# A change to a kernel

A Trainium2 kernel in raw Bass. Each change is traced through the code before it is run; then its result is given, and at the end why.

## The inputs

From the reference program:

~~~python
D_MODEL = 1024
BATCH = 1
SEQ = 1024
DEPTH = 1
CTX_LEN = 256
GRID_W = 64
GLA_HEADS = 4
GLA_DK = 128
GLA_DV = 256
GLA_KW = GLA_HEADS * GLA_DK
GLA_VW = GLA_HEADS * GLA_DV
GATE_RANK = 16
GATE_NORM = 16.0
CHUNK = 64
ROPE_BASE = 10000.0
POOL_WINDOWS = (2, 4, 8, 16)
POOL_GROUPS = 4
POOL_W = D_MODEL
POOL_GW = POOL_W // POOL_GROUPS
EPS = 1e-6
IN_SPLITS = (GLA_KW, GLA_KW, GLA_VW, GLA_VW, GATE_RANK, GATE_RANK, POOL_W, POOL_W, D_MODEL, D_MODEL)
D_IN = 2 * GLA_KW + 2 * GLA_VW + 2 * GATE_RANK + 2 * POOL_W + 2 * D_MODEL
HEAD_DIM = 64
N_HEADS = D_MODEL // HEAD_DIM
N_FOX_HEADS = N_HEADS // 2
N_SB_HEADS = N_HEADS - N_FOX_HEADS
FOX_WIDTH = N_FOX_HEADS * HEAD_DIM
SB_WIDTH = N_SB_HEADS * HEAD_DIM
MIX_WIDTH = FOX_WIDTH + SB_WIDTH
IN_COLS = 3 * FOX_WIDTH + N_FOX_HEADS + 3 * SB_WIDTH
D_FF = ((8 * D_MODEL // 3 + 127) // 128) * 128
CONV_WIDTH = 3
BLOCK_Q = 128
_drawn_inputs = setup_inputs
def setup_inputs(seed=0):
    out = dict(first_inputs(seed))
    for name, value in second_inputs(seed + 1).items():
        if name != "x":
            out[name + "_2"] = value
    return out
def setup_inputs(seed=0):
    import zlib
    import numpy as np
    out = dict(_drawn_inputs(seed))
    spreads = {}
    factors = {'b_mod': 3.776, 'conv_b_2': 5.013}
    for name, (base, spread) in spreads.items():
        noise = np.random.default_rng([zlib.crc32(name.encode()), seed]).standard_normal(out[name].shape)
        drawn = base * np.exp(spread * noise) if base else spread * noise
        out[name] = __import__('jax').numpy.asarray(drawn.astype(out[name].dtype))
    for name, factor in factors.items():
        out[name] = (out[name] * factor).astype(out[name].dtype)
    return out
~~~

## The kernel

This version passes the check below. Parts that the changes do not touch are left out, as marked.

~~~python
import numpy as np
import concourse.bass as bass
from concourse import mybir
F32 = mybir.dt.float32
F32R = mybir.dt.float32r
BF16 = mybir.dt.bfloat16
U8 = mybir.dt.uint8
U16 = mybir.dt.uint16
ALU = mybir.AluOpType
ACT = mybir.ActivationFunctionType
AX = mybir.AxisListType
P = 128
D = 1024
KT = D // P
T = 1024
TT = T // P
TC = 256
NB = 512
EPS = 1e-6
HEADS, DK, DV = 4, 128, 256
# ... lines 21 to 23 left out
CH = 128
# ... lines 25 to 33 left out
HD = 64
# ... lines 35 to 37 left out
DFF = 2816
FT = DFF // P
# ... lines 40 to 59 left out
GLA_JOBS = 10
# ... lines 61 to 67 left out
J_FFN = J_OUT2 + KT
# ... lines 69 to 71 left out
        self.known, self.at, self.n, self.loop, self.sems = known, {}, {}, {}, {}
# ... lines 73 to 76 left out
    def mark(self, engine, name, ins, turn=None):
        ins.then_inc(self.sems[engine], 1)
        self.n[engine] += 1
        key = (engine, name) if turn is None else (engine, name, turn)
        assert key not in self.at, key
        self.at[key] = (self.n[engine], self.loop.get(engine))
        return ins
    def value(self, engine, name, turn=None):
# ... lines 85 to 88 left out
        if (engine, name) not in table:
# ... lines 90 to 94 left out
        before, per = self.known.get(loop, (0, 1))
        return before + (n - before) + turn * per
    def wait(self, eng, engine, name, turn=None):
        if type(turn) is int and turn < 0:
            return
        eng.wait_ge(self.sems[engine], self.value(engine, name, turn))
    def wait_last(self, eng, engine, names, turn=None):
        self.wait(eng, engine, max(names, key=lambda name: self.value(engine, name, 0)), turn)
# ... lines 103 to 107 left out
        self.before = self.n[engine]
# ... lines 109 to 111 left out
        self.at[self.loop[engine]] = (self.before, per)
# ... lines 113 to 115 left out
def program(nc, a, out, known):
    base = (nc.sbuf_base + 511) // 512 * 512
    KB = 1024
    END = 229344 - base
    def sb(name, off, shape, dt=F32):
        return nc.alloc_sbuf_tensor_at(name, shape, dt, offset=base + off)[tuple(slice(None) for _ in shape)]
    H = [sb("H_hi", 0, [P, KT, T], F32R), sb("H_lo", 32 * KB, [P, KT, T], F32R)]
# ... lines 123 to 128 left out
    ident = sb("ident", C0 + 1152, [P, P])
# ... lines 130 to 138 left out
    W0 = C0 + 4608
# ... lines 140 to 144 left out
    G = [nc.alloc_psum_tensor(f"G{s}", [P, 2 * NB], F32)[:, :] for s in range(2)]
    S2 = nc.alloc_psum_tensor("S2", [P, 2 * NB], F32)[:, :]
    U2 = nc.alloc_psum_tensor("U2", [P, 2 * NB], F32)[:, :]
# ... lines 148 to 154 left out
    sem = nc.alloc_semaphore
    w_landed = [sem("w_landed0"), sem("w_landed1")]
    w_hi_made, w_ready, gemm_done = sem("w_hi_made"), sem("w_ready"), sem("gemm_done")
    S = Steps(known)
    S.start(nc, ("pe", "act", "dve", "pool"))
    engines = {"pe": nc.tensor, "act": nc.scalar, "dve": nc.vector, "pool": nc.gpsimd}
    def passes(slot, mov, tiles, dst, n_cols=T, late=None):
        return products((w_hi[:, slot], w_lo[:, slot]), mov, tiles, dst, n_cols, late)
    def products(weights, mov, tiles, dst, n_cols, late=None):
        (whi, wlo), (hi, lo) = weights, mov
# ... lines 165 to 188 left out
        dst, src = w_hi[:, slot, 0:kt, :], w_raw[:, slot, 0:kt, :]
# ... lines 190 to 201 left out
    def settle(eng, turn=None):
# ... lines 203 to 217 left out
        at = o = (o + step - 1) // step * step
# ... lines 219 to 237 left out
    rstd = take("x_rstd", [P, TT])
# ... lines 239 to 274 left out
    SLOTS = len(pre_w)
# ... lines 276 to 284 left out
        at = GLA_JOBS * (n - 1) if n < 5 else GLA_JOBS * ((n - 5) // 2) + 2 + (n - 5) % 2
# ... lines 286 to 296 left out
        hi, raw = pre_w[j % SLOTS][0][:, 0:kt, :], pre_raw[j % SLOTS][:, 0:kt, :]
# ... lines 298 to 309 left out
        (hi, lo), raw = (t[:, 0:kt, :] for t in pre_w[j % SLOTS]), pre_raw[j % SLOTS][:, 0:kt, :]
# ... lines 311 to 337 left out
    with nc.Block() as block:
# ... lines 339 to 662 left out
            def do(name, ins):
                S.mark("dve", name, ins)
                S.wait(v, "dve", name)
# ... lines 666 to 1171 left out
        def _(v):
            def me(name, h):
                S.wait(v, "dve", name, h)
# ... lines 1175 to 1257 left out
            for h in range(HEADS):
# ... lines 1259 to 1266 left out
                for d in range(2):
                    for i in range(4):
                        S.wait(v, "pe", f"updates {d}{i}", h)
                        for n in range(2):
# ... lines 1271 to 1273 left out
                            to = c + 1 if d == 0 else c - 1
# ... lines 1275 to 1305 left out
        X2 = take("x2", [P, KT, T])
        gs, bs = take("tiles_in", [P, 2, T]), take("tiles_made", [P, 2, T])
# ... lines 1308 to 1325 left out
        def low_parts(j0, first, pairs, kt=KT):
# ... lines 1327 to 1337 left out
        def low_part(eng, parts, k):
            return eng.tensor_tensor(parts[1][:, k, :], parts[1][:, k, :].bitcast(F32), parts[0][:, k, :].bitcast(F32), ALU.subtract)
# ... lines 1340 to 1431 left out
            def do(name, ins):
                S.mark("dve", name, ins)
                return name
            def me(name, turn=None):
                S.wait(v, "dve", name, turn)
# ... lines 1437 to 1472 left out
        TILES, STEPS, SHIFT = 2 * TT, 2 * TT * 2 * HEADS, 2
# ... lines 1474 to 1542 left out
        for half in range(2):
# ... lines 1544 to 1548 left out
        def over_features(dst, src):
            for n in range(2):
                mm = nc.tensor.matmul(dst[n], ones, src[:, n * NB:(n + 1) * NB], start=True, stop=True)
            return mm
        def halves_of(pair):
            return [pair[:, 0:NB], pair[:, NB:2 * NB]]
        def blocks_of(bank, w):
            return bank[:, 0:w * P].rearrange("p (b t) -> p b t", t=P)
        def own_rows(hh):
            return slice(HD * hh, HD * hh + HD)
        def other_rows(hh):
# ... lines 1560 to 1566 stand in the diff
            return par[:, R0["fn"] + k:R0["fn"] + k + 1]
        def read_of(k):
# ... lines 1569 to 1575 stand in the diff
        AREA = W0 + 64 * KB
        s0 = J_FFN % 2
# ... lines 1578 to 1584 left out
        summed = {"S1": sb("up_sum_1", hole(0, 6), [P, PAIRS_OF, P]), "S2": sb("up_sum_2", hole(1, 6), [P, PAIRS_OF, P])}
        summed |= {n: sb(f"up_sum_{n}", SLOT_AT[n][1], [P, PAIRS_OF, P]) for n in ("S3", "S4")}
        up_raw = [sb("up_raw0", 64 * KB, [P, 2, KT, P]), sb("up_raw1", AREA + 32 * KB, [P, 2, KT, P])]
        first_product = sb("first_product", AREA + 48 * KB, [P, NB])
        u2, u3 = sb("sum_u2", AREA, [P, NB]), sb("sum_u3", AREA + 2 * KB, [P, NB])
        un = sb("up_normed", AREA + 8 * KB, [P, 2, T])
# ... lines 1591 to 1596 stand in the diff
        def raw_loaded(eng, p):
            eng.wait_ge(raw_landed[p % 2], 32 * (p // 2) + 32)
        def slab_free(eng, p, name):
            if p:
                S.wait(eng, "pe", f"product {name}", p - 1)
            elif name in ("S2", "S1"):
                eng.wait_ge(gemm_done, J_FFN - 1)
            elif name in ("S3", "22"):
                eng.wait_ge(gemm_done, J_FFN)
        def slab_source(p, name):
            return summed[name] if name[0] == "S" else raw_part(p, name)
        def slab_high(eng, p, name):
            slab_free(eng, p, name)
            if name[0] == "S":
                S.wait(eng, "pool", f"made {name}", p)
            else:
                raw_loaded(eng, p)
            S.mark("act", f"high {name}", eng.activation(slot_hi[name], slab_source(p, name), ACT.Copy), p)
# ... lines 1615 to 1618 left out
        OUT_ORDER = (0, 2, 4, 6, 1, 3, 5, 7)
        EARLY_PAIRS = [(G[1], G[0], U2)[k % 3] for k in range(KT)]
        LATE_PAIRS = [(U2, G[1], G[0])[i % 3] for i in range(KT - 2)] + [G[1], U2]
# ... lines 1622 to 1636 left out
        def late_made(eng, i):
            if i % 2:
                eng.wait_ge(gemm_done, J_OUT2 + HEADS + i // 2 + 1)
            else:
                S.wait(eng, "pe", "out2 late", i)
# ... lines 1642 to 1698 left out
        def _(pe):
# ... lines 1700 to 1724 left out
            def piece(q, p):
                h, part = divmod(p, 3)
# ... lines 1727 to 1735 left out
                cols = slice(half * NB, half * NB + NB)
# ... lines 1737 to 1745 left out
            def scores(g):
# ... lines 1747 to 1759 left out
                for b in range((w + NB - 1) // NB):
                    cols = slice(b * NB, min(w, (b + 1) * NB))
# ... lines 1762 to 1774 left out
            def values(g):
                _, hh, tt = tile_of(g)
                r, at = g // TILES, g % 4 * HD
# ... lines 1778 to 1830 left out
            def parts(w_at, tiles, pair, lows=None):
# ... lines 1832 to 1877 left out
        def _(act):
# ... lines 1879 to 2005 left out
            S.wait(act, "pe", "sb spread")
# ... lines 2007 to 2010 left out
            S.wait(act, "pe", "fox spread")
# ... lines 2012 to 2014 left out
            for m in range(2, HEADS):
                parts_high(m)
# ... lines 2017 to 2057 stand in the diff
                S.mark("dve", name, ins, turn)
                return name
            def me(name, turn=None):
                S.wait(v, "dve", name, turn)
# ... lines 2062 to 2072 left out
            def diagonals(name, dst, rstd):
# ... lines 2074 to 2090 left out
            def evac(q, h):
# ... lines 2092 to 2104 left out
                cols = slice(half * NB, half * NB + NB)
# ... lines 2106 to 2133 left out
                    do("first", v.tensor_tensor_reduce(out=p, in0=(masked_sums if mask_in_sums(g) else fsum[hh])[:, 0:w], in1=Z[g % 2][:, 0:w], scale=1.0, scalar=1e30,
                                                       op0=ALU.add, op1=ALU.min, accum_out=mn[:, g % 2, :]), g)
# ... lines 2136 to 2140 left out
                    do("first", v.tensor_tensor_scan(left[:, T - w:T][:, ::-1], n_[:, 0:w][:, ::-1], n_[:, 0:w], 1.0, ALU.mult, ALU.bypass), g)
# ... lines 2142 to 2211 left out
            for k in range(KT):
# ... lines 2213 to 2215 left out
                if k == 0:
                    S.wait(v, "act", "sb spread")
# ... lines 2218 to 2225 left out
            do("out2 zero", v.memset(S2, 0.0))
            me("out2 zero")
# ... lines 2228 to 2271 stand in the diff
        LAST_F = FFN_GROUPS[LAST][1] - 1
        LAST_FT = FFN_GROUPS[LAST][0]
        ROWS = range(LAST_F + 1)
        AHEAD = 3
# ... lines 2276 to 2282 stand in the diff
        yr = [sb("y_rows0", W0 + 12 * KB, [P, D]), sb("y_rows1", W0 + 16 * KB, [P, D])]
        xr = [sb("x_rows0", W0 + 20 * KB, [P, D]), sb("x_rows1", W0 + 24 * KB, [P, D])]
        orow = [sb("out_rows0", W0 + 40 * KB, [P, D]), sb("out_rows1", W0 + 44 * KB, [P, D])]
        squared = sb("rows_squared", W0 + 48 * KB, [P, 2, NB])
        rows_landed, fin_landed = [sem(f"down_rows_landed{f}") for f in ROWS], sem("final_row_landed")
        tile_landed, x3_landed = [sem(f"act_landed{k}") for k in range(KT)], [sem(f"x3_landed{k}") for k in range(KT)]
# ... lines 2289 to 2295 left out
        row_raw = [sb(f"row_raw{f}", at[1], [P, D]) for f, at in enumerate(ROW_AT)]
        BANK = [G[1][:, 0:NB], G[1][:, NB:T], G[0][:, 0:NB], G[0][:, NB:T]]
# ... lines 2298 to 2304 stand in the diff
            if name in ("12", "S4"):
                return H[x][:, 2 * j + 1, tokens[0 if name == "12" else 1]]
# ... lines 2307 to 2309 left out
        def group_tile(jj):
            g, k = divmod(jj, KT)
            return (H, A)[g % 2], KT * g + k
# ... lines 2313 to 2315 left out
        def _(sp):
# ... lines 2317 to 2325 left out
            def store_act(p):
                S.wait(sp, "dve", "act made", p)
                sp.dma_start(act_d[p], made[:, p % 2, :]).then_inc(act_stored[p % 2], 16)
            def load_tile(t):
                (_, low), f = group_tile(t)
                act_in_memory(sp, f)
                sp.dma_start(low[:, t % KT, :].bitcast(F32), act_d[f]).then_inc(tile_landed[t % KT], 16)
# ... lines 2333 to 2346 left out
            S.wait(sp, "pe", "product 12", END_P)
            for t in range(6):
                load_tile(t)
            S.wait(sp, "pool", "low S1", END_P)
            load_tile(6)
            load_tile(7)
            store_act(END_P - 1)
            def load_x3(k):
# ... lines 2355 to 2373 stand in the diff
                        load_row(f)
                    for f in ROWS:
                        load_tile(2 * KT + f)
            sp.wait_ge(gemm_done, J_DOWN + DOWN_JOBS)
# ... lines 2378 to 2387 left out
        def _(g_):
            def made_sum(p, name, first, second, op):
                if name in ("S3", "S4"):
                    slab_free(g_, p, name)
                else:
                    S.wait(g_, "pool", f"low {name}", p - 1)
                S.mark("pool", f"made {name}", g_.tensor_tensor(summed[name], first, second, op), p)
# ... lines 2395 to 2419 stand in the diff
                low(p, "S4")
                low(p, "12")
# ... lines 2422 to 2443 stand in the diff
                    row_low(jj - KT - 2)
            row_low(4)
            row_low(5)
        @block.tensor
# ... lines 2448 to 2455 stand in the diff
                    for w, x in ((slot_hi, 0), (slot_hi, 1), (slot_lo, 0)):
# ... lines 2457 to 2492 stand in the diff
                product(p, "S2")
                S.wait(pe, "dve", "value sum", p - 1)
                product(p, "S1")
                S.wait(pe, "dve", "u2", p)
                product(p, "S3")
                S.wait(pe, "dve", "gate first", p)
                product(p, "22")
            def down(jj, freed):
                j = J_DOWN + jj
                parts, _ = group_tile(jj)
                pe.wait_ge(w_ready, j + 1)
                S.wait(pe, *freed)
                slot, dst = j % 2, G[(j + 1) % 2]
# ... lines 2506 to 2512 stand in the diff
                                           start=k == 0 and w is w_hi and m is parts[0], stop=k == KT - 1 and w is w_lo)
                mm.then_inc(gemm_done, 1)
# ... lines 2515 to 2545 left out
            for t in range(AHEAD + 1, TT):
# ... lines 2547 to 2551 left out
                else:
                    rows(t, ROWS[:3], [0])
                    turned(t)
                    rows(t, ROWS[3:], [0])
# ... lines 2556 to 2563 stand in the diff
                S.mark("act", "first product", act.activation(first_product, bank_of(p, 0), ACT.Copy), p)
            def tap(p, m):
                S.wait(act, "dve", ("gate half", "value half")[m], p)
                S.wait(act, "dve", "act made", p - 1)
                if m == 0:
                    S.wait(act, "act", "silu", p - 1)
                elif p == 0:
                    S.wait(act, "act", "rstd copied")
                k = p + m * FT
                S.mark("act", f"tap {m}", act.activation(y[m], un[:, m, :], ACT.Identity, bias=conv_col(0, k), scale=conv_col(3, k)), p)
            def silu(p):
                S.wait(act, "dve", "conv 0", p)
                S.wait(act, "dve", "act made", p - 1)
                S.mark("act", "silu", act.activation(silu_g, y[0], ACT.Silu), p)
            def tile_high(t):
                parts, _ = group_tile(t)
                act.wait_ge(tile_landed[t % KT], 16 * (t // KT) + 16)
                S.mark("act", "tile hi", act.activation(parts[0][:, t % KT, :], parts[1][:, t % KT, :].bitcast(F32), ACT.Copy), t)
            def down_high(jj):
                j = J_DOWN + jj
                split_hi(act, j, j % 2, j // 2 + 1)
# ... lines 2585 to 2634 stand in the diff
                    tile_high(KT + jj - 2)
# ... lines 2636 to 2647 left out
            for t in range(TT):
# ... lines 2649 to 2658 left out
                S.wait(act, "dve", f"rstd {t}")
                S.mark("act", f"staged {t}", act.activation(orow[t % 2][:, halves[0]], orow[t % 2][:, halves[0]], ACT.Identity, scale=rN[:, t:t + 1]))
        @block.vector
        def _(v):
            def do(name, ins, turn=None):
                S.mark("dve", name, ins, turn)
# ... lines 2665 to 2713 stand in the diff
                me("u3", p)
                S.wait(v, "act", "tap 1", p - 1)
                do("value first", v.tensor_tensor(un[:, 1, tokens[1]], u3, bank_of(p, 3), ALU.subtract), p)
            def value_first(p):
                S.wait(v, "pe", "product 22", p)
                do("value sum", v.tensor_tensor(un[:, 1, tokens[0]], u3, bank_of(p, 0), ALU.add), p)
                me("value sum", p)
                me("value first", p)
                do("value half", v.tensor_tensor(un[:, 1, :], un[:, 1, :], rt, ALU.mult), p)
            def conv(p, m):
                S.wait(v, "act", f"tap {m}", p)
                k, x, dst = p + m * FT, un[:, m, :], y[m]
                do(f"near {m}", v.scalar_tensor_tensor(dst[:, 1:T], x[:, 0:T - 1], conv_col(2, k), dst[:, 1:T], ALU.mult, ALU.add), p)
                me(f"near {m}", p)
                do(f"conv {m}", v.scalar_tensor_tensor(dst[:, 2:T], x[:, 0:T - 2], conv_col(1, k), dst[:, 2:T], ALU.mult, ALU.add), p)
            def product_made(p):
                S.wait(v, "act", "silu", p)
                me("conv 1", p)
# ... lines 2732 to 2753 stand in the diff
                value_first(p)
            gate_first(END_P)
            conv(END_P - 1, 1)
# ... lines 2757 to 2771 stand in the diff
                if jj < KT:
                    v.wait_ge(x3_landed[k], 16)
                v.wait_ge(gemm_done, J_DOWN + jj + 1)
# ... lines 2775 to 2800 left out
def slabs(w, cols, r0=0, kt=KT):
# ... lines 2802 to 2838 left out
    half = np.array([1, 2, 4, 8])[:, None]
# ... lines 2840 to 2862 left out
    _, steps = write_down({})
    nc, _ = write_down(steps)
    return run(nc, [arrays], core_ids=[0]).results[0]["out"]
~~~

## The check

Each version is built for the chip and then run in the instruction-level simulator with its race detector on. The run must end, and the outputs must be finite and agree with the reference within bounds. A version can fail by a data race, a semaphore race, a deadlock, NaN or inf, wrong values, a read of memory that it has not written, or a refusal by the build. The simulator fills memory that was never written with NaN and refuses most reads of bytes that still belong to an earlier tile. The race detector takes semaphore waits and drains, with what follows from them, as order. Queue order serves between TensorE's matmuls and transposes, except in the row-tile case below; on another engine it does not order a compute instruction's write after an earlier compute instruction's read, whatever the distance. It also counts as data races, when nothing orders them, two engines on one PSUM bank and 32-partition quadrant, reads included; two matmuls from different row tiles of one tiling mode into one bank and quadrant; and two Pool instructions in which different Q7 cores both read or both write the same 16 partitions, the cores being counted from each operand's start partition. A wait on an engine's compute instruction covers its earlier compute instructions. Most reads of SBUF or PSUM bytes last written under another tensor's name are refused, padding included.

## Change 1, to the kernel above

~~~diff
--- before.py
+++ after.py
@@ -1560,7 +1560,7 @@
             return own_rows(1 - hh)
         tokens = (slice(0, NB), slice(NB, T))
         x3_d, act_d = scratch("x3_d", (KT, P, T)), scratch("act_d", (FT, P, T))
-        x3_stored, raw_landed = [sem("x3_stored0"), sem("x3_stored1")], [sem("up_landed0"), sem("up_landed1")]
+        x3_stored, raw_landed = [sem(f"x3_stored{k}") for k in range(KT)], [sem("up_landed0"), sem("up_landed1")]
         act_stored = [sem("act_stored0"), sem("act_stored1")]
         PAIRS_OF = KT // 2
         def ffn_gain(k):
@@ -1569,7 +1569,7 @@
             return tokens[0] if k % 2 == 0 else slice(0, T)
         T_raw = sb("sums_raw", W0 + 32 * KB, [P, 4, PAIRS_OF, NB])
         T_hi, T_lo = sb("sums_hi", W0, [P, 4, PAIRS_OF, NB], F32R), sb("sums_lo", W0 + 32 * KB, [P, 4, PAIRS_OF, NB], F32R)
-        x_last = sb("x_last_scaled", W0 + 8 * KB, [P, 2, NB])
+        TERM_AT = (3, 2, 0, 1)
         def hole(x, k):
             return (32 * x + 4 * k + 2) * KB
         SPAN = 2 * KB
@@ -1591,6 +1591,11 @@
         silu_g = sb("silu_gate", AREA + 16 * KB, [P, T])
         made = sb("made", AREA + 24 * KB, [P, 2, T])
         UP_ORDER = ("11", "S4", "12", "S2", "S1", "S3", "22")
+        def sums_high(i, js):
+            S.mark("act", f"sums' high part {i} {js.start}", nc.scalar.activation(T_hi[:, TERM_AT[i], js], T_raw[:, TERM_AT[i], js], ACT.Copy))
+        def sums_low(i, js):
+            S.wait(nc.vector, "act", f"sums' high part {i} {js.start}")
+            S.mark("dve", f"sums' low part {i} {js.start}", nc.vector.tensor_tensor(T_lo[:, TERM_AT[i], js], T_raw[:, TERM_AT[i], js], T_hi[:, TERM_AT[i], js].bitcast(F32), ALU.subtract))
         def raw_part(p, name):
             m, half = int(name[0]) - 1, int(name[1]) - 1
             return up_raw[p % 2][:, m, :, :].rearrange("p (j e) c -> p j e c", e=2)[:, :, half, :]
@@ -2017,41 +2022,48 @@
                 for k in (2 * m - 4, 2 * m - 3):
                     S.wait(act, "dve", "fox normed", k)
                     S.mark("act", "fox hi", act.activation(A[0][:, k, :], fox[:, k, :], ACT.Copy), k)
-            def scaled_high(k):
-                act.wait_ge(x3_stored[k % 2], 16 * (k // 2) + 16)
+            def high(k, cols, name, turn=None):
+                S.mark("act", name, act.activation(H[0][:, k, cols], X2[:, k, cols], ACT.Identity, scale=ffn_gain(k)), turn)
+            def scaled(k):
+                act.wait_ge(x3_stored[k], 16)
+                S.wait(act, "dve", "out2 lo", k)
                 S.mark("act", "x3 scaled", act.activation(X2[:, k, :], X2[:, k, :], ACT.Identity, scale=ffn_gain(k)), k)
-                S.wait(act, "act", "x3 scaled", k)
-                S.mark("act", "out2 hi", act.activation(H[0][:, k, read_of(k)], X2[:, k, read_of(k)], ACT.Copy), k)
             parts_high(HEADS)
             parts_high(HEADS + 1)
             for i, k in enumerate(OUT_ORDER):
                 if i in (2, 4):
                     parts_high(HEADS + i // 2 + 1)
+                if i == 7:
+                    for name in ("S1", "S2"):
+                        slab_high(act, 0, name)
+                    S.wait(act, "dve", "sums 0", 3)
+                    sums_high(0, slice(3, 4))
+                    S.wait(act, "dve", "sums 1", 2)
+                    sums_high(1, slice(0, 3))
+                    S.wait(act, "dve", "out2 last 1")
+                    high(k, tokens[1], "out2 last hi 1")
+                    S.wait(act, "dve", "sums 1", 3)
+                    sums_high(1, slice(3, 4))
+                    S.wait(act, "dve", "out2 last 0")
+                    high(k, tokens[0], "out2 last hi 0")
+                else:
+                    S.wait(act, "dve", "out2 job", k)
+                act.dma_start(x3_d[k], X2[:, k, :]).then_inc(x3_stored[k], 16)
+                if i == 7:
+                    S.wait(act, "pe", "product 11", 0)
+                    S.mark("act", "first product", act.activation(first_product, G[1][:, 0:NB], ACT.Copy), 0)
+                if i:
+                    S.wait(act, "dve", "out2 sum", OUT_ORDER[i - 1])
+                S.mark("act", "out2 square", act.activation(bs[:, 1, :], X2[:, k, :], ACT.Square), k)
+                if i < 7:
+                    high(k, read_of(k), "out2 hi", k)
+                if 2 <= i < 6:
+                    scaled(OUT_ORDER[i - 2])
                 if i == 6:
                     for name in ("11", "S4", "12"):
                         slab_high(act, 0, name)
-                    S.wait(act, "dve", "sums 1 to 0")
-                    S.mark("act", "sums' high part 1", act.activation(T_hi[:, 2, 0:1], T_raw[:, 2, 0:1], ACT.Copy), 0)
-                if i == 7:
-                    for name in ("S1", "S2"):
-                        slab_high(act, 0, name)
-                if i:
-                    scaled_high(OUT_ORDER[i - 1])
-                if i == 5:
-                    S.wait(act, "dve", "sums 0 of", KT // 2 - 1)
-                    S.mark("act", "sums' high part 0", act.activation(T_hi[:, 3], T_raw[:, 3], ACT.Copy))
-                if i < KT - 1:
-                    S.wait(act, "dve", "out2 job", k)
-                else:
-                    for n in (1, 0):
-                        S.wait(act, "dve", f"out2 last {n}")
-                        S.mark("act", f"out2 last hi {n}", act.activation(H[0][:, k, tokens[n]], X2[:, k, tokens[n]], ACT.Identity, scale=ffn_gain(k)))
-                    for n in (1, 0):
-                        S.mark("act", f"x3 last scaled {n}", act.activation(x_last[:, n, :], X2[:, k, tokens[n]], ACT.Identity, scale=ffn_gain(k)))
-                act.dma_start(x3_d[k], X2[:, k, :]).then_inc(x3_stored[k % 2], 16)
-                if i:
-                    S.wait(act, "dve", "out2 sum", OUT_ORDER[i - 1])
-                S.mark("act", "out2 square", act.activation(bs[:, 1, :], X2[:, k, :], ACT.Square), k)
+                    S.wait(act, "dve", "sums 0", 2)
+                    sums_high(0, slice(0, 3))
         @block.vector
         def _(v):
             def do(name, ins, turn=None):
@@ -2228,44 +2240,42 @@
             def first_sums(j):
                 S.wait(v, "act", "x3 scaled", 2 * j)
                 x = X2[:, 2 * j, :]
-                if j >= 2:
-                    do("sums 1 begun", v.tensor_tensor(T_raw[:, 2, j, :], x[:, tokens[0]], x[:, tokens[1]], ALU.subtract), j)
-                do("sums 0 of", v.tensor_tensor(T_raw[:, 3, j, :], x[:, tokens[0]], x[:, tokens[1]], ALU.subtract), j)
+                do("sums 0", v.tensor_tensor(T_raw[:, TERM_AT[0], j, :], x[:, tokens[0]], x[:, tokens[1]], ALU.subtract), j)
             def second_sums(j):
-                S.wait(v, "act", "x3 scaled", 2 * j + 1)
-                me("sums 0 of", j)
-                do(f"sums 1 to {j}", v.tensor_tensor(T_raw[:, 2, j, :], X2[:, 2 * j + 1, tokens[1]], T_raw[:, 3, j, :], ALU.add))
-            def out2_low(k):
-                S.wait(v, "act", "out2 hi", k)
-                do("out2 lo", v.tensor_tensor(H[1][:, k, read_of(k)], X2[:, k, read_of(k)], H[0][:, k, read_of(k)].bitcast(F32), ALU.subtract), k)
-            for i, k in enumerate(OUT_ORDER):
-                if i:
-                    out2_low(OUT_ORDER[i - 1])
+                k = 2 * j + 1
+                me("sums 0", j)
+                do("sums 1", v.scalar_tensor_tensor(T_raw[:, TERM_AT[1], j, :], X2[:, k, tokens[1]], ffn_gain(k), T_raw[:, TERM_AT[0], j, :], ALU.mult, ALU.add), j)
+            def out2_low(k, cols, name, turn=None):
+                S.wait(v, "act", name.replace("lo", "hi"), turn)
+                do(name, v.scalar_tensor_tensor(H[1][:, k, cols], X2[:, k, cols], ffn_gain(k), H[0][:, k, cols].bitcast(F32), ALU.mult, ALU.subtract), turn)
+            def last_half(n):
+                k = OUT_ORDER[-1]
+                do(f"out2 last {n}", v.tensor_tensor(X2[:, k, tokens[n]], X2[:, k, tokens[n]], LATE_PAIRS[-1][:, tokens[n]], ALU.add))
+                me(f"out2 last {n}")
+            for i, k in enumerate(OUT_ORDER[:-1]):
                 me("out2 with sb", k)
                 late_made(v, i)
-                if i < KT - 1:
-                    do("out2 job", v.tensor_tensor(X2[:, k, :], X2[:, k, :], LATE_PAIRS[i], ALU.add), k)
-                else:
-                    for n in (1, 0):
-                        do(f"out2 last {n}", v.tensor_tensor(X2[:, k, tokens[n]], X2[:, k, tokens[n]], LATE_PAIRS[i][:, tokens[n]], ALU.add))
-                    for n in (1, 0):
-                        S.wait(v, "act", f"out2 last hi {n}")
-                        do(f"out2 last lo {n}", v.scalar_tensor_tensor(H[1][:, k, tokens[n]], X2[:, k, tokens[n]], ffn_gain(k), H[0][:, k, tokens[n]].bitcast(F32), ALU.mult, ALU.subtract))
-                    S.wait(v, "act", "x3 scaled", OUT_ORDER[i - 1])
-                    me("sums 1 begun", 2)
-                    do("sums 1 to 2", v.tensor_tensor(T_raw[:, 2, 2, :], T_raw[:, 2, 2, :], X2[:, 5, tokens[1]], ALU.add))
+                do("out2 job", v.tensor_tensor(X2[:, k, :], X2[:, k, :], LATE_PAIRS[i], ALU.add), k)
+                if i >= 3:
+                    first_sums(i - 3)
+                if i >= 5:
+                    second_sums(i - 5)
                 S.wait(v, "act", "out2 square", k)
                 if i:
                     me("out2 sum", OUT_ORDER[i - 1])
-                do("out2 sum", v.tensor_tensor(bs[:, 0, :] if i == KT - 1 else S2, S2, bs[:, 1, :], ALU.add), k)
-                if 1 <= i <= 4:
-                    first_sums(i - 1)
-                if i in (5, 6):
-                    second_sums(i - 5)
-                if i == 6:
-                    S.wait(v, "act", "sums' high part 0")
-                    me("sums 1 to 1")
-                    do("sums' low part 0", v.tensor_tensor(T_lo[:, 3], T_raw[:, 3], T_hi[:, 3].bitcast(F32), ALU.subtract))
+                do("out2 sum", v.tensor_tensor(S2, S2, bs[:, 1, :], ALU.add), k)
+                out2_low(k, read_of(k), "out2 lo", k)
+            second_sums(2)
+            me("sums 1", 2)
+            sums_low(0, slice(0, 3))
+            late_made(v, KT - 1)
+            last_half(1)
+            second_sums(3)
+            me("sums 1", 3)
+            sums_low(0, slice(3, 4))
+            last_half(0)
+            for n in (1, 0):
+                out2_low(OUT_ORDER[-1], tokens[n], f"out2 last lo {n}")
         w_up, w_down = a["w_up_2"], [a[f"w_down_2_{g}"] for g in range(len(FFN_GROUPS))]
         rN = gains
         LAST = len(FFN_GROUPS) - 1
@@ -2276,7 +2286,6 @@
         END_P = FT - 1
         J_DOWN = J_FFN
         DOWN_JOBS = LAST * KT
-        POOLED_TILES = (4,)
         rt = bs[:, 1, :]
         y = [U2, S2]
         fin_row = sb("final_row", W0 + 8 * KB, [P, D])
@@ -2298,7 +2307,7 @@
         def bank_of(p, i):
             return BANK[((0, 1, 2, 3), (2, 1, 3, 0), (3, 1, 0, 2))[p % 3][i]]
         BANK_AT = {"11": 0, "S4": 2, "12": 0, "S2": 1, "S1": 3, "S3": 1, "22": 0}
-        SUM_AT = {"S1": 3, "S2": 2, "S3": 0, "22": 1}
+        SUM_AT = {"S1": TERM_AT[0], "S2": TERM_AT[1], "S3": TERM_AT[2], "22": TERM_AT[3]}
         def up_moving(name, x, j):
             if name == "11":
                 return H[x][:, 2 * j, tokens[0]]
@@ -2355,19 +2364,21 @@
                 if k >= KT - 2:
                     act_in_memory(sp, END_P - KT + 1 + k)
                 sp.dma_start(X2[:, k, :], x3_d[k]).then_inc(x3_landed[k], 16)
-            store_act(END_P)
             load_down(2)
+            S.wait(sp, "dve", "value sum", END_P)
             load_x3(0)
             load_x3(1)
             load_down(3)
             S.wait(sp, "pe", "product 22", END_P)
+            load_tile(KT)
+            store_act(END_P)
             for k in range(2, KT):
-                load_tile(KT + k - 2)
                 load_x3(k)
+                load_tile(KT + k - 1)
             for jj in range(4, DOWN_JOBS):
                 load_down(jj)
-                if jj < 6:
-                    load_tile(KT + jj + 2)
+                if jj == 4:
+                    load_tile(2 * KT - 1)
                 elif jj == KT + 2:
                     sp.wait_ge(gemm_done, J_DOWN + KT)
                     for f in range(4):
@@ -2395,25 +2406,19 @@
             def low(p, name):
                 S.wait(g_, "act", f"high {name}", p)
                 S.mark("pool", f"low {name}", g_.tensor_tensor(slot_lo[name], slab_source(p, name), slot_hi[name].bitcast(F32), ALU.subtract), p)
-            def tile_low(t):
-                parts, _ = group_tile(t)
-                S.wait(g_, "act", "tile hi", t)
-                S.mark("pool", "tile lo", low_part(g_, parts, t % KT), t)
             def row_low(f):
                 S.wait(g_, "act", f"row hi {f}")
                 S.mark("pool", f"row lo {f}", g_.tensor_tensor(row_lo[f], row_raw[f], row_hi[f].bitcast(F32), ALU.subtract))
             def down_low(jj):
                 split_lo(J_DOWN + jj, (J_DOWN + jj) % 2)
-            def third_sums(js, first):
-                S.mark("pool", f"sums 2 {js.start}", g_.tensor_tensor(T_raw[:, 0, js], first, X2[:, 2 * js.start:2 * js.stop - 1:2, tokens[1]], ALU.subtract))
-            def third_low(js):
-                S.wait(g_, "act", f"sums' high part 2 {js.start}")
-                S.mark("pool", f"sums' low part 2 {js.start}", g_.tensor_tensor(T_lo[:, 0, js], T_raw[:, 0, js], T_hi[:, 0, js].bitcast(F32), ALU.subtract))
-            for p in range(FT):
+            def first_made(p):
                 raw_loaded(g_, p)
                 made_sum(p, "S1", raw_part(p, "21"), raw_part(p, "22"), ALU.add)
                 S.wait(g_, "pool", "made S1", p)
                 made_sum(p, "S2", summed["S1"], raw_part(p, "11"), ALU.subtract)
+            for p in range(FT):
+                if p != 1:
+                    first_made(p)
                 low(p, "11")
                 S.wait(g_, "pool", "made S2", p)
                 made_sum(p, "S4", raw_part(p, "12"), summed["S2"], ALU.subtract)
@@ -2422,22 +2427,12 @@
                 low(p, "S2")
                 low(p, "S1")
                 if p == 0:
-                    g_.wait_ge(gemm_done, J_FFN)
-                    S.wait(g_, "act", "x3 scaled", KT - 3)
-                    third_sums(slice(0, 3), X2[:, 1:KT - 1:2, tokens[1]])
-                    S.wait(g_, "act", "x3 last scaled 1")
-                    third_sums(slice(3, 4), x_last[:, 1:2, :])
+                    first_made(1)
                 made_sum(p, "S3", raw_part(p, "11"), raw_part(p, "21"), ALU.subtract)
-                if p == 0:
-                    third_low(slice(0, 3))
                 low(p, "S3")
-                if p == 0:
-                    third_low(slice(3, 4))
                 low(p, "22")
             S.wait(g_, "pe", "product S1", END_P)
             down_low(0)
-            for t in POOLED_TILES:
-                tile_low(t)
             for jj in range(1, DOWN_JOBS):
                 down_low(jj)
                 if KT + 2 <= jj < KT + 6:
@@ -2448,8 +2443,8 @@
         def _(pe):
             def product(p, name, last_sums=None):
                 S.wait(pe, "pool", f"low {name}", p)
-                dst = bank_of(p, BANK_AT[name])
-                first = name not in ("12", "S3")
+                dst = U2[:, tokens[0]] if (p, name) == (0, "S3") else bank_of(p, BANK_AT[name])
+                first = name not in ("12", "S3") or (p, name) == (0, "S3")
                 for j in range(PAIRS_OF):
                     if last_sums and j == PAIRS_OF - 1:
                         S.wait(pe, *last_sums)
@@ -2457,36 +2452,34 @@
                         mm = pe.matmul(dst, w[name][:, j, :], up_moving(name, x, j), start=first and j == 0 and w is slot_hi and x == 0,
                                        stop=j == PAIRS_OF - 1 and w is slot_lo, skip_group_check=not first)
                 S.mark("pe", f"product {name}", mm, p)
+            def sums_ready(i):
+                S.wait(pe, "dve", f"sums' low part {i} 0")
+                return "dve", f"sums' low part {i} 3"
             S.wait(pe, "dve", "out2 lo", KT - 2)
             S.wait(pe, "dve", "out2 job", 5)
             product(0, "11")
-            S.wait(pe, "dve", "sums' low part 0")
-            product(0, "S1")
+            product(0, "S1", sums_ready(0))
             S.wait(pe, "dve", "out2 last lo 1")
             product(0, "S4")
+            S.wait(pe, "dve", "out2 last lo 0")
+            S.wait(pe, "act", "first product", 0)
+            product(0, "12")
+            product(0, "S2", sums_ready(1))
+            product(0, "S3", sums_ready(2))
+            S.wait(pe, "act", "gate copied")
+            product(0, "22", sums_ready(3))
             S.wait(pe, "dve", "out2 sum", KT - 1)
             for t in range(TT):
                 mm = pe.matmul(S2[:, t:t + 1], bs[:, 0, t * P:(t + 1) * P], ones[:, 0:1], start=True, stop=True)
             S.mark("pe", "out2 summed", mm)
-            S.wait(pe, "dve", "out2 last lo 0")
-            S.wait(pe, "act", "first product", 0)
-            product(0, "12")
-            S.wait(pe, "dve", "sums' low part 1 1")
-            product(0, "S2", ("dve", "sums' low part 1 3"))
-            S.wait(pe, "act", "out2 root")
-            S.wait(pe, "dve", "out2 diagonals")
-            S.mark("pe", "out2 spread", over_features(halves_of(S2), bs[:, 0, :]))
-            S.wait(pe, "pool", "sums' low part 2 0")
-            S.wait(pe, "dve", "u2", 0)
-            product(0, "S3", ("pool", "sums' low part 2 3"))
-            S.wait(pe, "dve", "sums' low part 3")
-            S.wait(pe, "dve", "gate first", 0)
-            product(0, "22")
             for p in range(1, FT):
                 S.wait(pe, "dve", "third", p - 1)
                 product(p, "11")
                 S.wait(pe, "dve", "value first", p - 1)
                 product(p, "S4")
+                if p == 1:
+                    S.wait(pe, "dve", "out2 diagonals")
+                    S.mark("pe", "out2 spread", over_features(halves_of(S2), bs[:, 0, :]))
                 S.wait(pe, "act", "first product", p)
                 product(p, "12")
                 S.wait(pe, "dve", "u3", p - 1)
@@ -2506,7 +2499,7 @@
                 for k in range(KT):
                     if jj % KT == 0:
                         t = jj + k
-                        S.wait(pe, "pool" if t in POOLED_TILES else "dve", "tile lo", t)
+                        S.wait(pe, "dve", "tile lo", t)
                     for w, m in ((w_hi, parts[0]), (w_hi, parts[1]), (w_lo, parts[0])):
                         for n in range(2):
                             mm = pe.matmul(dst[:, halves[n]], w[:, slot, k, :], m[:, k, halves[n]],
@@ -2556,8 +2549,6 @@
                     rows(t, ROWS, [1])
         @block.scalar
         def _(act):
-            def sums_high(name, at, js):
-                S.mark("act", f"sums' high part {name} {js.start}", act.activation(T_hi[:, at, js], T_raw[:, at, js], ACT.Copy))
             def first_copied(p):
                 S.wait(act, "pe", "product 11", p)
                 S.wait(act, "dve", "u3", p - 1)
@@ -2585,50 +2576,55 @@
             def row_high(f):
                 act.wait_ge(rows_landed[f], 16)
                 S.mark("act", f"row hi {f}", act.activation(row_hi[f], row_raw[f], ACT.Copy))
-            S.wait(act, "dve", "sums 1 to 2")
-            sums_high(1, 2, slice(1, 3))
-            first_copied(0)
-            S.wait(act, "pool", "sums 2 0")
-            sums_high(2, 0, slice(0, 3))
+            def slabs_high(p, names):
+                for name in names:
+                    slab_high(act, p, name)
+            slabs_high(0, UP_ORDER[5:])
+            for j in range(PAIRS_OF):
+                S.wait(act, "dve", "sums 3", j)
+            for js in (slice(0, 3), slice(3, 4)):
+                sums_high(3, js)
+            S.wait(act, "pe", "product 12", 0)
+            S.mark("act", "gate copied", act.activation(un[:, 0, tokens[0]], bank_of(0, 0), ACT.Copy))
+            S.wait(act, "dve", "sums 2", 2)
+            sums_high(2, slice(0, 3))
+            S.wait(act, "dve", "sums 2", 3)
+            sums_high(2, slice(3, 4))
+            slabs_high(1, UP_ORDER)
             S.wait(act, "pe", "out2 summed")
             S.mark("act", "out2 root", act.activation(rN, S2[:, 0:TT], ACT.Sqrt, scale=1.0 / D, bias=epsc))
-            S.wait(act, "dve", "sums 1 to 3")
-            sums_high(1, 2, slice(3, 4))
-            S.wait(act, "pool", "sums 2 3")
-            sums_high(2, 0, slice(3, 4))
-            slab_high(act, 0, "S3")
-            slab_high(act, 0, "22")
-            S.wait(act, "dve", "sums 3 3")
-            S.mark("act", "sums' high part 3", act.activation(T_hi[:, 1], T_raw[:, 1], ACT.Copy))
+            first_copied(1)
             S.wait(act, "pe", "out2 spread")
             S.mark("act", "rstd copied", act.activation(rt, S2, ACT.Copy))
-            for p in range(FT):
-                if p:
-                    first_copied(p)
-                    tap(p - 1, 1)
-                more = p < END_P
-                if more:
-                    for name in UP_ORDER[:5]:
-                        slab_high(act, p + 1, name)
-                else:
-                    for t in range(2):
-                        tile_high(t)
-                    S.wait(act, "pe", "product S2", END_P)
-                    down_high(0)
+            tap(0, 0)
+            tap(0, 1)
+            slabs_high(2, UP_ORDER[:5])
+            silu(0)
+            tap(1, 0)
+            slabs_high(2, UP_ORDER[5:])
+            silu(1)
+            for p in range(2, END_P):
+                first_copied(p)
+                tap(p - 1, 1)
+                slabs_high(p + 1, UP_ORDER[:5])
                 tap(p, 0)
-                if more:
-                    for name in UP_ORDER[5:]:
-                        slab_high(act, p + 1, name)
-                else:
-                    for t in range(2, 5):
-                        tile_high(t)
+                slabs_high(p + 1, UP_ORDER[5:])
                 silu(p)
-            tap(END_P, 1)
-            tile_high(5)
+            first_copied(END_P)
+            tap(END_P - 1, 1)
+            for t in range(2):
+                tile_high(t)
+            S.wait(act, "pe", "product S2", END_P)
+            down_high(0)
+            for t in range(2, 6):
+                tile_high(t)
             S.wait(act, "pe", "product 22", END_P)
             down_high(1)
             for t in range(6, KT):
                 tile_high(t)
+            tap(END_P, 0)
+            silu(END_P)
+            tap(END_P, 1)
             for jj in range(2, DOWN_JOBS):
                 down_high(jj)
                 if jj < KT + 2:
@@ -2665,49 +2661,71 @@
                 return name
             def me(name, turn=None):
                 S.wait(v, "dve", name, turn)
-            def part_low(name, at, js):
-                S.wait(v, "act", f"sums' high part {name} {js.start}")
-                do(f"sums' low part {name} {js.start}", v.tensor_tensor(T_lo[:, at, js], T_raw[:, at, js], T_hi[:, at, js].bitcast(F32), ALU.subtract))
-            def fourth_sums(js, first):
-                do(f"sums 3 {js.start}", v.tensor_tensor(T_raw[:, 1, js], first, T_raw[:, 2, js], ALU.subtract))
-            me("sums 1 to 2")
-            fourth_sums(slice(0, 3), X2[:, 1:KT - 1:2, tokens[0]])
-            me("sums 3 0")
-            S.wait(v, "act", "sums' high part 1", 0)
-            do("sums' low part 1", v.tensor_tensor(T_lo[:, 2, 0:1], T_raw[:, 2, 0:1], T_hi[:, 2, 0:1].bitcast(F32), ALU.subtract), 0)
-            part_low(1, 2, slice(1, 3))
-            S.wait(v, "act", "x3 last scaled 0")
-            me("sums 1 begun", 3)
-            do("sums 1 to 3", v.tensor_tensor(T_raw[:, 2, 3:4], T_raw[:, 2, 3:4], x_last[:, 1:2, :], ALU.add))
-            me("sums 1 to 3")
-            fourth_sums(slice(3, 4), x_last[:, 0:1, :])
-            me("sums 3 3")
-            part_low(1, 2, slice(3, 4))
-            S.wait(v, "act", "out2 root")
-            do("out2 rstd", v.reciprocal(rN, rN))
-            me("out2 rstd")
-            do("out2 diagonals", v.tensor_tensor(bs[:, 0, :].rearrange("p (t c) -> p t c", c=P), ident.unsqueeze(1).to_broadcast([P, TT, P]),
-                                                 rN.unsqueeze(2).to_broadcast([P, TT, P]), ALU.mult))
-            S.wait(v, "act", "sums' high part 3")
-            do("sums' low part 3", v.tensor_tensor(T_lo[:, 1], T_raw[:, 1], T_hi[:, 1].bitcast(F32), ALU.subtract))
+            def third_sums(j):
+                k = 2 * j + 1
+                do("sums 2", v.scalar_tensor_tensor(T_raw[:, TERM_AT[2], j, :], X2[:, k, tokens[1]], ffn_gain(k), X2[:, k - 1, tokens[1]], ALU.mult, ALU.subtract), j)
+            def fourth_sums(j):
+                k = 2 * j + 1
+                do("sums 3", v.scalar_tensor_tensor(T_raw[:, TERM_AT[3], j, :], X2[:, k, tokens[0]], ffn_gain(k), T_raw[:, TERM_AT[1], j, :], ALU.mult, ALU.subtract), j)
+            parts_of = (slice(0, 3), slice(3, 4))
+            for j in range(PAIRS_OF):
+                fourth_sums(j)
+            me("sums 3", PAIRS_OF - 1)
+            for js in parts_of:
+                sums_low(1, js)
+            for j in range(PAIRS_OF):
+                third_sums(j)
+            me("sums 2", PAIRS_OF - 1)
+            for i in (2, 3):
+                for js in parts_of:
+                    sums_low(i, js)
+            S.wait(v, "act", "out2 square", KT - 1)
+            me("out2 sum", KT - 3)
+            do("out2 sum", v.tensor_tensor(bs[:, 0, :], S2, bs[:, 1, :], ALU.add), KT - 1)
+            def first_pair():
+                S.wait(v, "pe", "product S3", 0)
+                do("u2", v.tensor_tensor(u2, first_product, bank_of(0, 1), ALU.add), 0)
+                me("u2", 0)
+                do("u3", v.tensor_tensor(u3, u2, U2[:, tokens[0]], ALU.add), 0)
+                do("u4", v.tensor_tensor(u2, u2, bank_of(0, 3), ALU.subtract), 0)
+                me("u4", 0)
+                do("third", v.tensor_tensor(un[:, 0, tokens[1]], u2, bank_of(0, 2), ALU.add), 0)
+                me("u3", 0)
+                v.wait_ge(x3_stored[3], 16)
+                do("value first", v.tensor_tensor(un[:, 1, tokens[1]], u3, bank_of(0, 3), ALU.subtract), 0)
+                S.wait(v, "act", "out2 root")
+                do("out2 rstd", v.reciprocal(rN, rN))
+                me("out2 rstd")
+                do("out2 diagonals", v.tensor_tensor(bs[:, 0, :].rearrange("p (t c) -> p t c", c=P), ident.unsqueeze(1).to_broadcast([P, TT, P]),
+                                                     rN.unsqueeze(2).to_broadcast([P, TT, P]), ALU.mult))
+                S.wait(v, "pe", "product 22", 0)
+                do("value sum", v.tensor_tensor(un[:, 1, tokens[0]], u3, bank_of(0, 0), ALU.add), 0)
+                S.wait(v, "act", "rstd copied")
+                me("third", 0)
+                do("gate half", v.tensor_tensor(un[:, 0, :], un[:, 0, :], rt, ALU.mult), 0)
+                me("value sum", 0)
+                me("value first", 0)
+                do("value half", v.tensor_tensor(un[:, 1, :], un[:, 1, :], rt, ALU.mult), 0)
             def gate_first(p):
                 S.wait(v, "pe", "product 12", p)
                 S.wait(v, "act", "tap 0", p - 1)
-                if p == 0:
-                    S.wait(v, "act", "rstd copied")
                 do("gate first", v.tensor_tensor(un[:, 0, tokens[0]], bank_of(p, 0), rt[:, tokens[0]], ALU.mult), p)
             def second_sum(p):
                 S.wait(v, "pe", "product S2", p)
                 S.wait(v, "act", "first product", p)
                 do("u2", v.tensor_tensor(u2, first_product, bank_of(p, 1), ALU.add), p)
-            def gate_second(p):
+            def third(p):
                 S.wait(v, "pe", "product S1", p)
                 me("u2", p)
                 do("u4", v.tensor_tensor(u2, u2, bank_of(p, 3), ALU.subtract), p)
                 me("u4", p)
                 do("third", v.tensor_tensor(u2, u2, bank_of(p, 2), ALU.add), p)
+            def gate_half(p):
                 me("third", p)
                 do("gate half", v.tensor_tensor(un[:, 0, tokens[1]], u2, rt[:, tokens[1]], ALU.mult), p)
+            def gate_second(p):
+                third(p)
+                gate_half(p)
             def value_second(p):
                 S.wait(v, "pe", "product S3", p)
                 do("u3", v.tensor_tensor(u3, first_product, bank_of(p, 1), ALU.add), p)
@@ -2732,22 +2750,30 @@
                 if p >= 2:
                     act_in_memory(v, p - 2)
                 elif p == 1:
-                    v.wait_ge(x3_stored[1], 64)
+                    v.wait_ge(x3_stored[KT - 1], 16)
                 do("act made", v.tensor_tensor(made[:, p % 2, :], silu_g, y[1], ALU.mult), p)
             def tile_low(t):
                 parts, _ = group_tile(t)
                 S.wait(v, "act", "tile hi", t)
                 do("tile lo", low_part(v, parts, t % KT), t)
-            for p in range(END_P):
-                if p == 0:
-                    S.wait(v, "pool", "sums 2 3")
-                    second_sum(p)
-                    gate_first(p)
-                else:
-                    gate_first(p)
-                    conv(p - 1, 1)
-                    second_sum(p)
-                    product_made(p - 1)
+            first_pair()
+            me("gate half", 0)
+            conv(0, 0)
+            me("conv 0", 0)
+            gate_first(1)
+            second_sum(1)
+            conv(0, 1)
+            gate_second(1)
+            me("conv 1", 0)
+            value_second(1)
+            value_first(1)
+            product_made(0)
+            conv(1, 0)
+            for p in range(2, END_P):
+                gate_first(p)
+                conv(p - 1, 1)
+                second_sum(p)
+                product_made(p - 1)
                 gate_second(p)
                 value_second(p)
                 conv(p, 0)
@@ -2757,15 +2783,15 @@
             second_sum(END_P)
             product_made(END_P - 1)
             tile_low(0)
-            gate_second(END_P)
+            third(END_P)
+            tile_low(1)
             value_second(END_P)
-            for t in (1, 2, 3):
+            for t in range(2, KT):
                 tile_low(t)
+            gate_half(END_P)
+            value_first(END_P)
             conv(END_P, 0)
-            value_first(END_P)
             conv(END_P, 1)
-            for t in range(5, KT):
-                tile_low(t)
             product_made(END_P)
             for jj in range(DOWN_JOBS):
                 k = jj % KT
~~~

### Trace

1. The hunks in order.
- x3_stored: two semaphores become eight, one per k.
- x_last goes; TERM_AT = (3,2,0,1) names the T_raw/T_hi/T_lo rows; helpers sums_high and sums_low appear.
- ScalarE out2 tail: only OUT_ORDER[0..3] are scaled in X2; the odd k keep unscaled X2 and get the gain inside other operations. One x3_d store per k.
- VectorE out2 tail: sums 0, sums 1, last_half, sums_low.
- POOLED_TILES goes; SUM_AT goes through TERM_AT.
- SP: store_act(END_P), load_x3 and load_tile are reordered.
- Pool: third sums and tile_low go; first_made(1) is hoisted.
- PE: all seven products of pair 0 precede "out2 summed"; product (0, S3) goes to U2[:, 0:512]; the spread moves into p = 1.
- ScalarE and VectorE up phase: pairs 0 and 1 are peeled, and the END_P tail is reordered.

2. ScalarE out2 loop. OUT_ORDER = 0,2,4,6,1,3,5,7. `if 2 <= i < 6: scaled(OUT_ORDER[i - 2])` gives k = 0,2,4,6 at i = 2,3,4,5. Each does `act.wait_ge(x3_stored[k], 16)` and waits "out2 lo" k. VectorE reached that low part after waiting for square k and hi k, so the in-place scaling has all its X2[k] readers behind it.

3. Are the gains applied once? Even k: hi uses scale=gain, and lo is X2*gain - hi, read before the scaling. Odd k: X2 stays raw, and sums 1, 2 and 3 multiply X2[k] by ffn_gain(k). sums 2 also subtracts X2[k-1], which is scaled by then, because sums 0 waited for "x3 scaled". Arithmetic: sums 0 = a-b, sums 1 = d+(a-b), sums 2 = d-b, sums 3 = c-sums 1. These match the removed formulas.

4. T rows. T_raw and T_lo share bytes, so each sums_low destroys a row. Row 3 is read by second_sums(0..2) before `me("sums 1", 2)` and sums_low(0, 0:3), and by second_sums(3) before the 3:4 piece. Row 2 is read by fourth_sums 0..3 before `me("sums 3", PAIRS_OF - 1)`. ScalarE's reads are covered by the sums_high wait inside sums_low. Rows 0 and 1 are first written after `late_made(v, KT - 1)`, which is gemm_done >= J_OUT2+4+3+1 = J_FFN, so out2's matmuls are finished. What else sits at W0+18..22 KB when row 2's high part lands is in lines left out.

5. PSUM for pair 0. Banks: 11 and 12 in G1 low, S2 in G1 high, S4 in G0 low, S1 in G0 high, S3 in U2 low. LATE_PAIRS has G[1] for k = 5 and U2 for k = 7. PE waits "out2 job" 5 before 11, and "out2 last lo 0", behind both last halves, before S3. "22" restarts G1 low after "gate copied" has read 11+12, and "first product" was copied before 12. S3 now starts its own sum in U2 and u3 = u2 + U2, the same value as accumulating onto S2. tap(0,0) writes U2 only after "gate half", behind u3. The spread in S2 follows diagonals, behind "out2 root", and tap 1 in S2 follows "rstd copied".

6. Deadlock around p = 0/1? ScalarE's slabs_high(1) needs PE's pair-0 products and Pool's made S4 and made S3 of p = 1. Pool's first_made(1) needs only low S1 and S2 of 0 and raw 1. PE's "out2 summed" needs "out2 sum" 7, which VectorE reaches after sums_low(3). PE's product(1, S4) needs "value first" 0, ahead of the root wait on VectorE. The spread then feeds "rstd copied", then "gate half". slabs_high(2, first five) needs PE up to product(1, S1), whose waits are u3 0 and value sum 0. No cycle shows. When raw 1 is loaded is left out.

7. un reuse on VectorE: conv(1,0) now comes after value_first(1), and gate_first(2) writes un[:,0,0:512] right behind it. Is the read finished? gate_first(2) waits product 12 of 2, which waits "first product" 2, which follows silu(1) on ScalarE, and silu(1) waits "conv 0" of 1. Ordered.

8. Tail of END_P: gate_half reads u2 before value_first, so SP's wait on "value sum" END_P covers it before load_x3(0). The other loads follow product 22 and store_act(END_P), which waits for "act made" END_P. tile_high 0..5 overwrite H after product 12; S2, S1, S3 and 22 take their moving data from T. ScalarE does tile highs 6 and 7 before tap(END_P,0), and VectorE does tile_low 2..7 before gate_half; product 22 needs only "gate first", so this moves forward.

9. Which X2 bytes are reused, and are the stores out? The address of X2 comes from take and is left out, but the waits on stores 3 and 7 before un[1] and made[1] suggest an overlay. Whatever the address, SP later does `sp.dma_start(X2[:, k, :], x3_d[k])` for all eight k, reading DRAM that ScalarE's store writes and overwriting SBUF that the store reads.

10. The waits that prove each store complete: k = 0,2,4,6 in scaled(k); k = 3 by `v.wait_ge(x3_stored[3], 16)`; k = 7 by `v.wait_ge(x3_stored[KT - 1], 16)`. The old code had scaled_high for every k but 7, and `x3_stored[1], 64` for the last. For k = 1 and k = 5 no printed line waits on x3_stored[1] or x3_stored[5]. Is there something inside load_x3? Its `def` is line 2354, and the body begins at 2355 with `if k >= KT - 2`, which concerns act_d. SP's wait on "value sum" END_P brings VectorE's knowledge only: stores 0,2,3,4,6,7.

11. Could the wait on store 7 stand for 1 and 5? All eight were issued on one ScalarE queue. The Trainium skill's DMA page says completion is not FIFO per issuing engine and that the completion semaphore is the ordering an author has. It also says that an engine's increment lands after that engine's earlier writes; with k = 16 for every store that may make the bytes safe on silicon. The stated detector takes semaphore waits and what follows from them, and gives no order between two DMAs of one queue. So load_x3(1) is unordered with store 1, in X2[:,1] and in x3_d[1]; likewise k = 5. Lines 2317-2325 and 2333-2346 of SP are left out. An unchanged wait there on the old counts, such as 64, could no longer be met, so a cover there is unlikely.

12. Weighing. Arithmetic, banks and the peeled waits held up. The one opening is the pair of stores 1 and 5, which lost their completion waits when the semaphores were split, while SP still reloads the same DRAM and SBUF bytes. The detector should report it on any schedule unless it credits the queue's increments with order. The forecast is a data race.

Verdict before the run: it fails with a data race (chance of passing: 35 in 100).

### Result

The version passed the check. It also gave the right result on a Trainium2 chip.

## Why change 1 passed

A near version failed with a data race:

~~~text
RaceCondition: Single-core race (core 0)
WRITE(x2_7152) without proper synchronization with prior op READ(sum_u3_8741) which is DVE instruction #1378, but this WRITE is only synchronized with DVE instructions through #1377. The current op is SDMA packets on HWDGE queue of SP (qSPDynamicHW) engines 0,1,2,3,4,5,6,7,8,9,10,11,12,13,14,15 (#301 on engine 0).
Prior Instruction I-22019 : DVE TensorTensor wait:S[pe_steps]>=911 out=[dt.float32@up_normed_8742_set+1024:[[2048, 128], [1, 512]]] in=[dt.float32@sum_u3_8741_set:[[512, 128], [1, 512]], dt.float32@G1_set:[[1024, 128], [1, 512]]] op=AluOpType.add  update:S[dve_steps]++1
[cut]
~~~

From that version to this one:

~~~diff
--- before.py
+++ after.py
@@ -2366,5 +2366,5 @@
                 sp.dma_start(X2[:, k, :], x3_d[k]).then_inc(x3_landed[k], 16)
             load_down(2)
-            S.wait(sp, "dve", "gate half", END_P)
+            S.wait(sp, "dve", "value sum", END_P)
             load_x3(0)
             load_x3(1)
~~~

The easiest place to break was SP's early reload of `X2`. The base version put `store_act(END_P)`, which waits for "act made" of `END_P`, ahead of `load_x3(0)`. The change moves that store later, so one new line protects the first two reloads: `S.wait(sp, "dve", "value sum", END_P)`.

The near version waited for "gate half" instead. Its message names a write of `x2` against DVE #1378, which reads `sum_u3` and G1, adds, and writes `un` at +1024. That is "value sum", `v.tensor_tensor(un[:, 1, tokens[0]], u3, bank_of(p, 0), ALU.add)`. The wait reached only #1377. In the new tail `gate_half(END_P)` stands just before `value_first(END_P)`, so #1377 is "gate half".

The message shows that a reload of `X2` covers `u3`. "value sum" is the last printed reader of `u3`, and `u2`'s last reader, "gate half", is earlier; a wait on an engine's compute instruction covers its earlier compute instructions. Reloads from k = 2 follow `store_act(END_P)`, hence "act made".

The deciding rule, a wait on a compute instruction covers it and that engine's earlier compute instructions but nothing later, comes from the stated check and shows in the message. The version also gave the right result on the chip; the near version on a chip is not run.

The trace in hindsight. Step 11 went wrong. It found the Trainium skill's statement on DMA ordering, that a semaphore increment lands only after every earlier write from that SDMA engine, and then assumed without support that the detector "gives no order between two DMAs of one queue". Each store moves `X2[:, k, :]` over 128 partitions, so k = 16 engines, and store 7 is issued last. VectorE's `v.wait_ge(x3_stored[KT - 1], 16)` runs before "value sum" of `END_P`, so SP's wait inherits it, and stores 1 and 5 are covered on every engine. That the detector credits exactly this is likely; the run does not name it.

Step 8 took the wait before `load_x3(0)` as enough but looked only at `u2`, not at `u3`, and said the other loads follow product 22 and `store_act(END_P)`; `load_x3(1)`, `load_down(3)` and `load_tile(KT)` precede the store. Step 4 names only part of the range: a T row is 8 KiB, so `T_hi` row 2, j 0 to 2, is `W0` + 16 to 22 KB; the base version already wrote the first 2 KB of it at `i == 6`, so 18 to 22, and with j 3 also 22 to 24, is what now lands earlier.

To carry over. When a reload into shared bytes is moved ahead of a store whose wait protected it, find the last reader of the bytes in the new instruction order and check that the wait covers that one, as a wait on it or on a later compute instruction of its engine does. When per-tile DMA semaphores replace shared ones, check whether a waited later DMA of the same queue that uses all 16 engines already covers the unwaited earlier ones.
